# A change to a kernel

A Trainium2 kernel in Tile. Each change is traced through the code before it is run; then its result is given, and at the end why.

## The inputs

From the reference program:

~~~python
D_MODEL = 1024
BATCH = 1
SEQ = 1024
DEPTH = 1
DEC_BATCH = 8
DEC_SEQ = 4
PAST_LEN = 512
PAGE_SIZE = 128
MIX_WIDTH = D_MODEL
ATTN_WIDTH = MIX_WIDTH // 2
SSM_WIDTH = MIX_WIDTH - ATTN_WIDTH
HEAD_DIM = 64
N_HEADS = ATTN_WIDTH // HEAD_DIM
SSM_GROUP = 16
N_GROUPS = SSM_WIDTH // SSM_GROUP
STATE_DIM = 64
D_FF = 4 * D_MODEL
PLE_DIM = 256
Q_BLOCK = 128
IN_WIDTH = 3 * ATTN_WIDTH + N_HEADS + SSM_WIDTH
ALPHA = (2.0 * DEPTH) ** 0.25
BETA = (8.0 * DEPTH) ** -0.25
LN_EPS = 1e-5
FGATE_BIAS = 3.0
DT_MIN = 1e-3
DT_MAX = 1e-1
NEG_INF = -1e30
kernel_name = "fox_s5_parallel_heads_deepnorm_step"
~~~

The reference program's inputs, by name, type and shape:

~~~text
x_prompt: float32 [1, 1024, 1024]
x_sample: float32 [8, 4, 1024]
cache_k: float32 [1, 40, 128, 8, 64]
cache_v: float32 [1, 40, 128, 8, 64]
cache_logf: float32 [1, 40, 128, 8]
state_re: float32 [1, 8, 32, 64]
state_im: float32 [1, 8, 32, 64]
page_table: int32 [8, 4]
p_prompt: float32 [1, 1, 1024, 256]
p_sample: float32 [1, 8, 4, 256]
ln_in_g: float32 [1024]
ln_in_b: float32 [1024]
w_in: float32 [1, 1024, 2056]
b_f: float32 [1, 8]
lam_re: float32 [1, 32, 64]
lam_im: float32 [1, 32, 64]
log_dt: float32 [1, 32]
b_re: float32 [1, 32, 64, 16]
b_im: float32 [1, 32, 64, 16]
c_re: float32 [1, 32, 16, 64]
c_im: float32 [1, 32, 16, 64]
d_skip: float32 [1, 32, 16]
w_glu: float32 [1, 512, 512]
b_glu: float32 [1, 512]
w_out: float32 [1, 1024, 1024]
ln1_g: float32 [1, 1024]
ln1_b: float32 [1, 1024]
w_up: float32 [1, 1024, 4096]
w_down: float32 [1, 4096, 1024]
w_pe: float32 [1, 256, 1024]
w_pg: float32 [1, 1024, 1024]
b_pg: float32 [1, 1024]
ln2_g: float32 [1, 1024]
ln2_b: float32 [1, 1024]
~~~

## The kernel

This version passes the check below. Parts that the changes do not touch are left out, as marked.

~~~python
from contextlib import ExitStack
import numpy as np
import concourse.bass as bass
import concourse.tile as tile
from concourse import mybir
F32 = mybir.dt.float32
F32R = mybir.dt.float32r
I32 = mybir.dt.int32
U32 = mybir.dt.uint32
AF = mybir.ActivationFunctionType
ALU = mybir.AluOpType
AX = mybir.AxisListType
PSUM = bass.MemoryType.PSUM
DRAM = bass.MemoryType.DRAM
D = 1024
T = 1024
NS = 32
NT = T + NS
KD = D // 128
CH = NT // 3
HN = NT // 2
PC = NT // 4
H = 8
HD = 64
AW = 512
L = 8
NC = T // L
CB = NC + 8
NG = 32
GH = 16
FF = 4096
ALPHA = float(2.0 ** 0.25)
EPS = 1e-5
NEG = -1e30
TWO_PI = 6.283185307179586
MAGIC = 12582912.0
# ... lines 37 to 45 left out
    b4, h, q = r // 32, (r // 4) % 8, r % 4
    for half in range(2):
# ... lines 48 to 60 left out
def fox_s5_step(tc, a, o):
    nc = tc.nc
    V, S, G, PE, SY = nc.vector, nc.scalar, nc.gpsimd, nc.tensor, nc.sync
    ctx = ExitStack()
    def pool(name, bufs=1, stack=ctx, side="left", space=None):
        if space is DRAM:
            return stack.enter_context(tc.tile_pool(name=name, bufs=bufs, space=space))
        kw = {} if space is None else {"space": space}
        return stack.enter_context(tc.tile_pool(name=name, bufs=bufs, side=side, reuse_waits="tile", **kw))
    def tt(e, out, x, y, op):
        e.tensor_tensor(out, x, y, op=op)
    def ts(e, out, x, s1, op0, s2=None, op1=None):
        if op1 is None:
            e.tensor_scalar(out, x, s1, None, op0=op0)
        else:
            e.tensor_scalar(out, x, s1, s2, op0=op0, op1=op1)
    def stt(out, x, s, y, op0, op1):
        V.scalar_tensor_tensor(out=out, in0=x, scalar=s, in1=y, op0=op0, op1=op1)
    def f(x):
        return x.bitcast(F32)
    MUL, ADD, SUB, MAX, MIN = ALU.mult, ALU.add, ALU.subtract, ALU.max, ALU.min
# ... lines 82 to 85 left out
    def psum(name, **bufs):
        if cur:
            cur["ctx"].close()
        cur["ctx"] = ExitStack()
        cur["pool"] = pool(name, stack=cur["ctx"], space=PSUM)
        cur["bufs"] = bufs
    def bank2(name, tag="w"):
        return cur["pool"].tile([128, 2, 512], F32, tag=tag, name=name, bufs=cur["bufs"][tag])
    def bank(name="x", tag="b"):
        return cur["pool"].tile([128, 512], F32, tag=tag, name=name, bufs=cur["bufs"][tag])
    psum("psA", w=2, f=4)
    cst = cp.tile([128, OM], F32, name="cst")
    ident = cst[:, IDENT:IDENT + 128]
    hd = dp.tile([NT, D], F32, name="hd")
    qd = dp.tile([2, AW, NT], F32, name="qd")
    kkd = dp.tile([2, AW, NT], F32, name="kkd")
    vd = dp.tile([NT, AW], F32, name="vd")
    mixd = dp.tile([D, NT], F32, name="mixd")
    ud = dp.tile([4, 128, L * CB], F32, name="ud")
    yd = dp.tile([4, 128, L * CB], F32, name="yd")
    kd = dp.tile([NG, GH, 128], F32, name="kd")
    rld = dp.tile([H, T], F32, name="rld")
    cad = dp.tile([H, 8, T], F32, name="cad")
    pfd = dp.tile([8, H, 512], F32, name="pfd")
    lfd = dp.tile([8, H, 4], F32, name="lfd")
    pcd = dp.tile([64, 512], F32, name="pcd")
    w_in = a["w_in"][0]
    tiles = [(i * 128, 128) for i in range(8)] + [(T, NS)]
    mh = cp.tile([128, 1], F32, name="mh")
    V.memset(mh, -0.5)
    def tok_rows(prompt, sample, t0, r):
        return prompt[t0:t0 + r] if t0 < T else sample
    x_p, x_s = a["x_prompt"][0], a["x_sample"].rearrange("b t d -> (b t) d")
    def col128(vec, n, name, p=cp):
        t = p.tile([128, n], F32, name=name)
        SY.dma_start(out=t, in_=vec.rearrange("(k p) -> p k", p=128))
        return t
    def bcast(vec, name, p):
        t = p.tile([128, D], F32, name=name)
        SY.dma_start(out=t, in_=vec.rearrange("(o d) -> o d", o=1).broadcast_to([128, D]))
        return t
    def split(x, hi, lo, e=V):
        S.copy(hi, x)
        tt(e, lo, x, f(hi), SUB)
    def fold(out, ps, p):
        x = p.tile([NS, 512], F32, tag="fold", name="fold", bufs=1)
        S.copy(x, ps[32:64])
        tt(V, out, x, ps[0:32], ADD)
    def newest(engine):
        return [i for i in nc.cur_bb.bb.instructions if i.engine == engine][-1]
    def load_w(ap, nk=8):
        raw = wp.tile([128, nk, 128], F32, tag="raw", name="raw", bufs=2)
        SY.dma_start(out=raw, in_=ap.rearrange("(k p) c -> p k c", p=128))
        hi = wp.tile([128, nk, 128], F32R, tag="whi", name="whi", bufs=2)
        lo = wp.tile([128, nk, 128], F32R, tag="wlo", name="wlo", bufs=2)
        S.copy(hi, raw)
        tt(V, lo, raw, f(hi), SUB)
        return hi, lo
    def mm3(outs, w, x, nk):
        whi, wlo = w
        xhi, xlo = x
        for out, c0, n in outs:
            for k in range(nk):
                for i, (wt, xt) in enumerate(((whi, xhi), (whi, xlo), (wlo, xhi))):
                    PE.matmul(out, lhsT=wt[:, k], rhs=xt[:, k, c0:c0 + n],
                              start=(k == 0 and i == 0), stop=(k == nk - 1 and i == 2))
    def dense(w, x, nk, n=CH, last=CH):
        p2, p1 = bank2("mm2"), bank("mm1")
        mm3([(p2[:, 0, :n], 0, n), (p2[:, 1, :n], n, n), (p1[:, :last], 2 * n, last)], w, x, nk)
        return p2[:, :, :n], p1[:, :last]
    def ln_norm(p, halves, r):
        st = p.tile([128, 2, 6], F32, tag="lnst", name="st", bufs=3)
        for j, x in enumerate(halves):
            V.bn_stats(out=st[:r, j, :], in_=x)
        mv = p.tile([128, 2], F32, tag="lnmv", name="mv", bufs=3)
        V.bn_aggr(out=mv[:r], in_=st[:r])
        rs = p.tile([128, 1], F32, tag="lnrs", name="rs", bufs=3)
        ts(V, rs[:r], mv[:r, 1:2], EPS, ADD)
        tt(G, rs[:r], rs[:r], mh[:r], ALU.pow)
        nb = p.tile([128, 1], F32, tag="lnnb", name="nb", bufs=3)
        stt(nb[:r], mv[:r, 0:1], -1.0, rs[:r], MUL, MUL)
        return nb, rs
    hctx = ExitStack()
    hp = pool("hT", stack=hctx)
    hhi = hp.tile([128, KD, NT], F32R, name="hhi")
    hlo = hp.tile([128, KD, NT], F32R, name="hlo")
    with ExitStack() as st0:
        lp = pool("ln0", stack=st0, side="right")
        def load_x(i):
            t0, r = tiles[i]
            xt = lp.tile([128, D], F32, tag="x", name="xt", bufs=4)
            SY.dma_start(out=xt[:r], in_=tok_rows(x_p, x_s, t0, r))
            return xt
        hts = []
        def prep(i):
            xt = xts[i] if i < len(xts) else load_x(i)
            r = tiles[i][1]
            nb, rs = ln_norm(lp, [xt[:r, :512], xt[:r, 512:]], r)
            ht = lp.tile([128, D], F32, tag="h", name="ht", bufs=3)
            S.activation(out=ht[:r], in_=xt[:r], func=AF.Identity, scale=rs[:r], bias=nb[:r])
            tt(V, ht[:r], ht[:r], g_b[:r], MUL)
            hr = lp.tile([128, D], F32, tag="hr", name="hr", bufs=4)
            tt(G if i else V, hr[:r], ht[:r], b_b[:r], ADD)
            hts.append(hr)
# ... lines 190 to 193 left out
        zero = lp.tile([128, 512], F32R, name="zero")
        G.memset(f(zero), 0.0)
        for _ in range(22):
            PE.matmul(bank("warm", "f"), lhsT=zero[:, 0:128], rhs=zero, start=True, stop=True)
        acts, loads_ = [], []
        wvh = lp.tile([128, KD, AW], F32R, name="wvh")
        wvl = lp.tile([128, KD, AW], F32R, name="wvl")
        prep(0)
        for k in range(0, KD, 2):
            raw = lp.tile([128, 2, AW], F32, tag="rawv", name="rawv", bufs=4)
# ... lines 204 to 206 left out
        for i, (t0, r) in enumerate(tiles):
# ... lines 208 to 218 left out
            if thin:
                xx = lp.tile([128, KD, 2 * NS], F32R, name="xx")
# ... lines 221 to 234 left out
            vs = lp.tile([128, AW], F32, tag="v", name="vs", bufs=2)
# ... lines 236 to 255 left out
    with ExitStack() as st1:
# ... lines 257 to 259 left out
        def bc(x, shape, *axes):
            for ax in axes:
                x = x.unsqueeze(ax)
            return x.broadcast_to(shape)
        def small(name):
            return sc.tile([128, NG], F32, name=name)
        def flip(name="xps"):
            return bank(name, "f")
        lamt = sc.tile([64, 2, 64], F32, name="lamt")
# ... lines 269 to 271 left out
        ps = flip()
        PE.transpose(ps[:, 0:64], lamt.rearrange("g j p -> g (j p)"), ident[0:64, 0:64])
        lam = sc.tile([128, 2, NG], F32, name="lam")
# ... lines 275 to 278 left out
        def exp_acc(x, name):
            n, r, q = small(name + "n"), small(name + "r"), small(name + "q")
            ni = sc.tile([128, NG], I32, name=name + "i")
# ... lines 282 to 300 left out
        def wrap(x, name):
            n, r = small(name + "n"), small(name + "r")
            ts(V, n, x, 1.0 / TWO_PI, MUL, MAGIC, ADD)
            ts(V, n, n, MAGIC, SUB)
            stt(r, n, -C1, x, MUL, ADD)
            stt(r, n, -C2, r, MUL, ADD)
            stt(r, n, -C3, r, MUL, ADD)
            ts(V, r, r, 3.1415925, MIN, -3.1415925, MAX)
            return r
        hpi = sc.tile([128, 1], F32, name="hpi")
# ... lines 311 to 321 left out
        pr = sc.tile([128, 9, NG], F32, name="pr")
        pi = sc.tile([128, 9, NG], F32, name="pi")
# ... lines 324 to 327 left out
        ta = sc.tile([128, 4, NG], F32, name="ta")
# ... lines 329 to 353 left out
        bbr, bbi = (sc.tile(sh, F32, name=n) for n in ("bbr", "bbi"))
        bri = ep.tile([128, 2, NG, GH], F32, tag="e", name="bri")
        bre, bim = bri[:, 0], bri[:, 1]
        tc1 = ep.tile(sh, F32, tag="kt", name="tc1", bufs=1)
# ... lines 358 to 366 left out
        p1, p2 = (sc.tile([128, 9, NG], F32, name=n) for n in ("p1", "p2"))
        q1, q2 = (sc.tile([128, L, NG], F32, name=n) for n in ("q1", "q2"))
# ... lines 369 to 378 left out
        crr, cii = (sc.tile([128, NG, GH], F32, name=n) for n in ("crr", "cii"))
        for dst, nm in ((crr, "c_re"), (cii, "c_im")):
            ct = ep.tile([128, 4, 2, HD], F32, tag="e", name="ct")
# ... lines 382 to 387 left out
        h0 = sc.tile([128, 8, NG], F32, name="h0")
        h0w = sc.tile([128, 8, NG], F32, name="h0w")
        for dst, order in ((h0, ("state_re", "state_im")), (h0w, ("state_im", "state_re"))):
            t = ep.tile([128, 2, 2, HD], F32, tag="e", name="h0t")
# ... lines 392 to 397 left out
        fs = sc.tile([128, 8, NG], F32, name="fs")
        a4 = sc.tile([128, 2, NG], F32, name="a4")
# ... lines 400 to 406 left out
        hlast = sc.tile([128, NG], F32, name="hlast")
# ... lines 408 to 414 left out
        fr, fh, fl_ = (sc.tile([128, 16], F32, name=n) for n in ("fr", "fh_", "fl_"))
        fhr = sc.tile([128, 16], F32R, name="fhr")
        m8p = sc.tile([128, 16], F32, name="m8p")
# ... lines 418 to 426 left out
        def tables(m):
            tcos = sp.tile(sh, F32, tag="tcos", name="tcos")
            tsin = sp.tile(sh, F32, tag="tsin", name="tsin")
            q = slice(4 * m, 4 * m + 4)
            t1, t2 = (sp.tile(sh, F32, tag=n, name=n) for n in ("ra", "rb"))
            tt(V, t1, bc(fh[:, q], sh, 2), bc(iota, sh, 1), MUL)
            tt(V, t2, bc(fl_[:, q], sh, 2), bc(iota, sh, 1), MUL)
            n = sp.tile(sh, F32, tag="rc", name="rn")
# ... lines 435 to 444 left out
        dsk = sc.tile([128, 8], F32, name="dsk")
# ... lines 446 to 449 left out
        def operators(m):
            gs = slice(8 * m, 8 * m + 8)
            def outer(x, y, n):
                xb = x[:, gs].unsqueeze(2).broadcast_to([128, 8, n, GH])
                yb = y[:, :, gs].rearrange("p j g -> p g j").unsqueeze(3).broadcast_to([128, 8, n, GH])
                return xb, yb
            pt_ = sp.tile([128, 8, 9, GH], F32, tag="pts", name="pts", bufs=2)
            tmp = sp.tile([128, 8, 9, GH], F32, tag="cat", name="cat", bufs=1)
# ... lines 458 to 461 left out
            ab = sp.tile([128, 8, L, GH], F32, tag="ab", name="ab", bufs=1)
            abt = sp.tile([128, 8, L, GH], F32, tag="cat", name="abt", bufs=1)
# ... lines 464 to 466 left out
            q_ = sp.tile([128, 8, 128], F32, tag="qt", name="qt", bufs=2)
# ... lines 468 to 473 left out
            bs = sp.tile([128, 8, 32], F32, tag="bs", name="bs")
# ... lines 475 to 484 left out
            ks = sp.tile([128, 2, 128], F32, tag="ks", name="ks", bufs=1)
# ... lines 486 to 491 left out
            tp = sp.tile([128, 8, 128], F32, tag="toep", name="toep", bufs=2)
# ... lines 493 to 497 left out
        def chunks(w):
            for c in range(3):
                ps = bank("mmc", ptag[0])[:, :CH]
                mm3([(ps, c * CH, CH)], w, (hhi, hlo), KD)
                yield c, ps
        u_t = {}
        def project_u(m):
# ... lines 505 to 509 left out
            us = sp.tile([128, L, CB], F32, tag="us", name="us", bufs=1)
# ... lines 511 to 519 left out
            ut = sp.tile([128, 8, CB], F32, tag="ut", name="ut", bufs=2)
# ... lines 521 to 524 left out
        def mixer(m):
            ut, q_, pt_, tp = u_t.pop(m), qt.pop(m), pts.pop(m), toep.pop(m)
            q4 = slice(4 * m, 4 * m + 4)
            xs = sp.tile([128, 4, 2, CB], F32, tag="xs", name="xs")
# ... lines 529 to 540 left out
            xa, xb, ra, rb = (sp.tile(sh, F32, tag=n, name=n) for n in ("xa", "xb", "ra", "rb"))
# ... lines 542 to 547 left out
            rm = sp.tile(sh, F32, tag="rc", name="rm")
# ... lines 549 to 555 left out
            hs = sp.tile([128, 4, 2, NC + 1], F32, tag="hs", name="hs")
            G.memset(hs[:, :, :, 0:1], 0.0)
            ha, hb = (sp.tile(sh, F32, tag=n, name=n) for n in ("ra", "rb"))
            ra, rb = (sp.tile(sh, F32, tag=n, name=n) for n in ("rc", "rd"))
# ... lines 560 to 571 left out
            yg = sp.tile([128, 8, CB], F32, tag="us", name="yg")
# ... lines 573 to 591 left out
        idx = sc.tile([32, 1], I32, name="idx")
        SY.dma_start(out=idx, in_=pt32)
        pf = ep.tile([32, 128, H], F32, tag="e", name="pf")
# ... lines 595 to 597 left out
        pfh = ep.tile([32, H, 128], F32, tag="e", name="pfh")
# ... lines 599 to 601 left out
        c2 = ep.tile([64, 2, 512], F32, tag="e", name="c2")
        SY.dma_start(out=c2[:, 0], in_=pfd.rearrange("b h t -> (b h) t"))
        G.memset(c2[:, 1], 1.0)
        pc = ep.tile([64, 512], F32, tag="e", name="pc")
        V.tensor_tensor_scan(out=pc, data0=c2[:, 1], data1=c2[:, 0], initial=0.0, op0=MUL, op1=ADD)
# ... lines 607 to 611 left out
        rawf = sp.tile([128, KD, H], F32, tag="ra", name="rawf")
        SY.dma_start(out=rawf, in_=w_in[:, 3 * AW:3 * AW + H].rearrange("(k p) c -> p k c", p=128))
        wf = sp.tile([128, KD, 40], F32R, tag="xs", name="wf")
# ... lines 615 to 617 left out
        bf = sc.tile([8, 1], F32, name="bf")
        SY.dma_start(out=bf, in_=a["b_f"].rearrange("o h -> h o"))
        fx = ep.tile([8, 3, CH], F32, tag="e", name="fx")
# ... lines 621 to 629 left out
        ps = flip()
        for i, (t0, r) in enumerate(tiles):
            PE.transpose(ps[:r, i * 8:i * 8 + 8], fxf[:, t0:t0 + r], ident[0:8, 0:8])
        A, B, C, Dd = (sp.tile([128, 72], F32, tag=t, name=n) for n, t in
# ... lines 634 to 649 left out
        lf = ep.tile([8, NT], F32, tag="e", name="lf")
# ... lines 651 to 661 left out
        one = sp.tile([8, T], F32, tag="qt", name="one", bufs=2)
        G.memset(one, 1.0)
        c_ = ep.tile([8, T], F32, tag="e", name="csum")
        V.tensor_tensor_scan(out=c_, data0=one, data1=lf[:, 0:T], initial=0.0, op0=MUL, op1=ADD)
        cx = ep.tile([128, T], F32R, tag="e", name="cx")
# ... lines 667 to 673 left out
        ks_t = cp.tile([128, 4, NS], F32, name="kst")
        qs_t = cp.tile([128, 4, NS], F32, name="qst")
        def project_k(m):
            w = load_w(w_in[:, AW + 128 * m:AW + 128 * (m + 1)])
            ke = ep.tile([128, NT], F32, tag="e", name="ke")
            for c, ps in chunks(w):
                cs_ = slice(c * CH, (c + 1) * CH)
                kh = ep.tile([128, CH], F32R, tag="eh", name="kh")
                kl = ep.tile([128, CH], F32R, tag="el", name="kl")
# ... lines 683 to 689 left out
            for u in range(3):
                p2_ = flip()
                if u < 2:
                    kt = ep.tile([128, 4, 128], F32, tag="kt", name="kt", bufs=1)
# ... lines 694 to 700 left out
                else:
                    kt = ep.tile([NS, 128], F32, tag="kts", name="kts", bufs=1)
                    S.copy(kt, p2_[0:NS, 0:128])
                    SY.dma_start(out=a["o_ks"][:, cs_], in_=kt)
        def project_q(m):
            w = load_w(w_in[:, 128 * m:128 * (m + 1)])
            for c, ps in chunks(w):
                cs_ = slice(c * CH, (c + 1) * CH)
                qh = ep.tile([128, CH], F32R, tag="eh", name="qh")
                ql = ep.tile([128, CH], F32R, tag="el", name="ql")
                S.mul(qh, ps, -0.125)
                stt(ql, ps, -0.125, f(qh), MUL, SUB)
                SY.dma_start(out=qd[0, 128 * m:128 * m + 128, cs_], in_=f(qh))
                SY.dma_start(out=qd[1, 128 * m:128 * m + 128, cs_], in_=f(ql))
            tt(G, qs_t[:, m], f(qh[:, CH - NS:CH]), f(ql[:, CH - NS:CH]), ADD)
        def last_states():
            so = ep.tile([128, 4, 128], F32, tag="kt", name="so", bufs=1)
            ps = flip()
            for u in range(2):
                PE.transpose(ps[:, u * 128:u * 128 + 128], fs[:, 4 * u:4 * u + 4].rearrange("p b g -> p (b g)"), ident)
            PE.transpose(ps[0:NG, 256:384], hlast, ident)
            S.copy(so[:, 0:2].rearrange("p u c -> p (u c)"), ps[:, 0:256])
            S.copy(so[0:NG, 2], ps[0:NG, 256:384])
            for ri, nm in enumerate(("re", "im")):
                cs_ = slice(ri * 64, ri * 64 + 64)
                G.dma_start(out=a["o_s%ss" % nm].rearrange("(u b) g p -> (b g) u p", u=2), in_=so[:, 0:2, cs_])
                G.dma_start(out=a["o_s%sp" % nm], in_=so[0:NG, 2, cs_])
# ... lines 728 to 741 left out
    h1x = pool("h1x", stack=h1ctx, side="right")
    h1p = pool("h1", stack=h1ctx, side="right")
    gp = pool("glu", stack=woctx, side="right")
    def hslot(j):
        return h1p.tile([128, 4 * HN], F32R, tag=f"h{j}", name=f"h{j}")
    def gslot(j, shape, d=F32):
        return gp.tile(shape, d, tag=f"g{j}", name=f"g{j}")
    for j in range(8):
        gslot(j, [128, L * CB if j < 6 else NT if j == 6 else D])
    def slot(j, d=F32R):
        return (h1x, h1b)[j // 2].tile([128, 2 * L * CB], d, tag=f"u{j}", name="u", bufs=1)
    ins_, vs_, rows = {}, {}, {}
    def loads(h):
        hs_ = slice(h * 64, h * 64 + 64)
        qt, kt = (hslot(h % 2 * 2 + j) for j in range(2))
        qa, qb, ka, kb = qt[:, 0:T], qt[0:68, T:2 * T], kt[:, 0:T], kt[0:68, T:2 * T]
        for j in range(2):
            SY.dma_start(out=f(qa[j * 64:j * 64 + 64]), in_=qd[0, hs_, 0:T])
            SY.dma_start(out=f(ka[j * 64:j * 64 + 64]), in_=kkd[j, hs_, 0:T])
        SY.dma_start(out=f(qb[0:64]), in_=qd[1, hs_, 0:T])
        SY.dma_start(out=f(kb[0:64]), in_=kkd[0, hs_, 0:T])
        SY.dma_start(out=f(qb[64:68]), in_=cad[h, 0:4])
        SY.dma_start(out=f(kb[64:68]), in_=cad[h, 4:8])
        ins_[h] = qa, qb, ka, kb
    def vload(h):
        vs_[h] = ap_.tile([128, 8, HD], F32, tag="vr", name="vr")
        SY.dma_start(out=vs_[h], in_=vd[0:T].rearrange("(i p) c -> p i c", p=128)[:, :, h * 64:h * 64 + 64])
    def weights(h):
        qa, qb, ka, kb = ins_.pop(h)
        nm = ap_.tile([128, 8], F32, tag="nm", name="nm")
        for i in range(8):
            W = 128 * (i + 1)
# ... lines 774 to 776 left out
            if nb == 2:
                nm1 = ap_.tile([128, 1], F32, tag="nm1", name="nm1")
            for c in range(nb):
                ps = bank("ss", "s")[:, 0:n]
                for x, y, kk in ((qb, kb, 68), (qa, ka, 128)):
                    PE.matmul(ps, lhsT=x[0:kk, qs_], rhs=y[0:kk, c * n:(c + 1) * n],
# ... lines 783 to 789 left out
            pr_ = ap_.tile([128, 512 * nb], F32, tag=f"row{nb}", name="row", bufs=4)
# ... lines 791 to 793 left out
            rows[h, i] = pr_
            yield
    def values(h):
        hs_ = slice(h * 64, h * 64 + 64)
        vr = vs_.pop(h)
        vv = ap_.tile([128, 8, 2, HD], F32R, tag="vv", name="vv")
        V.tensor_copy(vv[:, :, 0], vr)
        tt(G, vv[:, :, 1], vr, f(vv[:, :, 0]), SUB)
        for u in range(2):
            po = bank("po", "o")
            for j in range(4 * u + 4):
                i0 = max(j, 4 * u)
                n = 512 * (u + 1) - 128 * i0
                t = bank("tw", "t")[:, 0:n]
                for i in range(i0, 4 * u + 4):
                    PE.transpose(t[:, (i - i0) * 128:(i - i0) * 128 + 128], rows[h, i][:, j * 128:j * 128 + 128], ident)
                ph = ap_.tile([128, 512], F32R, tag="ph", name="ph", bufs=3)[:, 0:n]
                pl = ap_.tile([128, 512], F32R, tag="pl", name="pl", bufs=3)[:, 0:n]
                pe = ap_.tile([128, 512], F32, tag="pe", name="pe", bufs=4)[:, 0:n]
                S.copy(pe, t)
                V.tensor_copy(ph, pe)
                tt(G, pl, pe, f(ph), SUB)
                o = po[:, 512 - n:512]
                v = vv[:, j].rearrange("p a d -> p (a d)")
                PE.matmul(o, lhsT=v, rhs=ph, start=(j == 0), stop=False, skip_group_check=True)
                PE.matmul(o, lhsT=v, rhs=pl, start=False, stop=(j == 4 * u + 3), skip_group_check=True)
                yield
            ol = ap_.tile([64, 512], F32, tag="ol", name="ol", bufs=1)
            S.copy(ol, po[64:128])
            oh = ap_.tile([64, 512], F32, tag="oh", name="oh", bufs=1)
            tt(V, oh, po[0:64], ol, ADD)
            SY.dma_start(out=mixd[hs_, u * 512:u * 512 + 512], in_=oh)
    bg, bgt = [], [0.0, 0.0]
    def fill(t):
        bgt[1] += t
        while bg and bgt[0] < bgt[1]:
            x = next(bg[0], None)
            if x is None:
                bg.pop(0)
            else:
                bgt[0] += x
    def sample(bp):
        def page():
            t = bp.tile([128, AW], F32, tag="pg", name="pg", bufs=6)
            i, z = todo.pop(0)
            if z == "cache_k":
                pvs[i] = SY.value_load(idr[0:1, i:i + 1], min_val=0, max_val=a["cache_k"].shape[1] - 1)
            pv = pvs[i] if z == "cache_k" else pvs.pop(i)
            SY.dma_start(out=t, in_=a[z][0][bass.DynSlice(pv, 1)].rearrange("n t h d -> (n t) (h d)"))
            pages.append(t)
        st = slot(0, F32)
        qbd = st[:, 0:1024].rearrange("p (b k c) -> p b k c", b=8, k=4)
        om_c, vsm = st[:, 1024:1536], st[0:NS, 1536:2048]
        SY.dma_start(out=om_c, in_=a["consts"][:, OM:END])
        SY.dma_start(out=vsm, in_=vd[T:NT])
        idr = bp.tile([1, 32], I32, name="idr", bufs=1)
        SY.dma_start(out=idr, in_=pt32.rearrange("n w -> w n"))
        st = slot(1, F32)
        cc, nc_ = st[0:64, 0:516], st[0:64, 516:1032]
        p, pT = st[:, 1032:1548], st[:, 1548:2060].rearrange("p (g c) -> p g c", g=4)
        SY.dma_start(out=cc[:, 0:512], in_=pcd)
        l4 = bp.tile([64, 2, 4], F32, name="l4", bufs=1)
        SY.dma_start(out=l4[:, 0], in_=lfd.rearrange("b h t -> (b h) t"))
        G.memset(l4[:, 1], 1.0)
        V.tensor_tensor_scan(out=cc[:, 512:516], data0=l4[:, 1], data1=l4[:, 0], initial=0.0, op0=MUL, op1=ADD)
        ts(V, cc[:, 512:516], cc[:, 512:516], cc[:, 511:512], ADD)
        ts(V, nc_, cc, -1.0, MUL)
        G.memset(qbd, 0.0)
        for h in range(H):
            e = slice((h % 2) * 64, (h % 2) * 64 + 64)
            ts(G, qbd[e, :, h // 2, 4 * h:4 * h + 4], qs_t[e, h // 2].rearrange("p (b t) -> p b t", t=4), -1.0, MUL, 1.0, MUL)
        oT = bp.tile([128, 4, NS], F32, name="oT", bufs=1)
        pages, pvs = [], {}
        todo = [(16 * half + b4 * 4 + g, z) for half in range(2) for z in ("cache_k", "cache_v")
                for g in range(4) for b4 in range(4)]
        for _ in range(6 - 1):
            page()
        yield 0.0
        for half in range(2):
            sel = cst[0:64, SEL + half * 128:SEL + half * 128 + 128]
            ps = bank("ssm", "f")
            PE.matmul(ps, lhsT=sel, rhs=nc_[:, 0:512], start=True, stop=False, skip_group_check=True)
            for g in range(4):
                kT = slot(2 + g % 2, F32)[:, 0:2048].rearrange("p (a b c) -> p a b c", a=4, b=4)
                for b4 in range(4):
                    kp = pages.pop(0)
                    if todo:
                        page()
                    t = bank("tk", "f").rearrange("p (k c) -> p k c", k=4)
                    for hp_ in range(4):
                        PE.transpose(t[:, hp_], kp[:, hp_ * 128:hp_ * 128 + 128], ident)
                    if b4 % 2:
                        V.tensor_copy(kT[:, b4], t)
                    else:
                        S.copy(kT[:, b4], t)
                    yield 0.45
                for hp_ in range(4):
                    for b4 in range(4):
                        PE.matmul(ps[b4 * 32:b4 * 32 + 32, g * 128:g * 128 + 128], lhsT=qbd[:, half * 4 + b4, hp_],
                                  rhs=kT[:, b4, hp_], start=False, stop=(g == 3 and hp_ == 3),
                                  tile_position=(0, b4 * 32), skip_group_check=True)
                yield 0.95
            pn = bank("ssn", "f")[:, 0:8]
            PE.matmul(pn[:, 4:8], lhsT=sel, rhs=cc[:, 512:516], start=True, stop=False, skip_group_check=True)
            PE.matmul(pn[:, 0:4], lhsT=sel, rhs=nc_[:, 512:516], start=False, stop=False, skip_group_check=True)
            for b4 in range(4):
                rows = slice(b4 * 32, b4 * 32 + 32)
                b = half * 4 + b4
                for hp_ in range(4):
                    last = hp_ == 3 and b4 == 3
                    PE.matmul(pn[rows, 0:4], lhsT=qbd[:, b, hp_], rhs=ks_t[:, hp_, 4 * b:4 * b + 4], start=False,
                              stop=last, tile_position=(0, b4 * 32), skip_group_check=True)
            yield 0.9
            cq = bp.tile([128, 4], F32, tag="cq", name="cq")
            tt(V, cq, pn[:, 4:8], cst[:, QM:QM + 4], MUL)
            cq1 = bp.tile([128, 1], F32, tag="cq1", name="cq1")
            V.tensor_reduce(out=cq1, in_=cq, axis=AX.X, op=ADD)
            ts(V, p[:, 0:512], ps, cq1, ADD)
            stt(p[:, 512:516], pn[:, 0:4], cq1, cst[:, NM:NM + 4], ADD, ADD)
            nm = bp.tile([128, 1], F32, tag="nm", name="nm")
            V.tensor_reduce(out=nm, in_=p, axis=AX.X, op=MAX, negate=True)
            ll = bp.tile([128, 1], F32, tag="ll", name="ll")
            S.activation(out=p, in_=p, func=AF.Exp, bias=nm, accum_out=ll)
            V.reciprocal(ll, ll)
            ts(V, p, p, ll, MUL)
            yield 0.0
            t = bank("tpp", "f")
            for g in range(4):
                PE.transpose(t[:, g * 128:g * 128 + 128], p[:, g * 128:g * 128 + 128], ident)
            S.copy(pT.rearrange("p g c -> p (g c)"), t)
            pe = bp.tile([128, 8, 4], F32, tag="pe", name="pe")
            tt(V, pe, p[:, 512:516].unsqueeze(1).broadcast_to([128, 8, 4]),
               cst[:, BLK + half * 32:BLK + half * 32 + 32].rearrange("p (b t) -> p b t", t=4), MUL)
            t = bank("tpe", "f")
            PE.transpose(t[0:32, 0:128], pe.rearrange("p b t -> p (b t)"), ident)
            pnT = bp.tile([32, 128], F32, tag="pnT", name="pnT")
            S.copy(pnT, t[0:32, 0:128])
            yield 0.6
            po = bank("po", "f")
            for g in range(5):
                vps = [pages.pop(0) for b4 in range(4)] if g < 4 else [vsm] * 4
                for b4 in range(4):
                    rows = slice(b4 * 32, b4 * 32 + 32)
                    PE.matmul(po[rows], lhsT=pT[:, g, rows] if g < 4 else pnT[:, rows], rhs=vps[b4],
                              start=(g == 0), stop=(g == 4), tile_position=(0, b4 * 32), skip_group_check=True)
                for _ in range(4):
                    if todo:
                        page()
                yield 0.95
            om = bp.tile([128, AW], F32, tag="om", name="om", bufs=1)
            tt(V, om, po, om_c, MUL)
            t = bank("tpo", "f")
            for hp_ in range(4):
                PE.matmul(t[:, hp_ * 16:hp_ * 16 + 16], lhsT=om[:, hp_ * 128:hp_ * 128 + 128],
                          rhs=cst[:, OS:OS + 16], start=(hp_ == 0), stop=(hp_ == 3), skip_group_check=True)
            yield 0.3
            S.copy(oT[:, :, half * 16:half * 16 + 16], t[:, 0:64].rearrange("p (k c) -> p k c", k=4))
        SY.dma_start(out=mixd[0:AW, T:NT].rearrange("(k p) c -> p k c", p=128), in_=oT)
    NB = L * CB
    ys = []
    def load_y(m):
        t = gslot(m, [128, NB])
        if m < 3:
            SY.dma_start(out=t, in_=yd[m])
        else:
            for g in range(8):
                SY.dma_start(out=t[g * 16:g * 16 + 16].rearrange("p (l c) -> p l c", l=L),
                             in_=yd[m].rearrange("(l h) (g c) -> g h l c", l=L, g=8)[g])
        ys.append(t)
    def glu():
        def load_g(m):
            raw, hi, lo = (wp.tile([128, 4, 256], d, tag=t, name=t, bufs=2)
                           for t, d in (("raw", F32), ("whi", F32R), ("wlo", F32R)))
            SY.dma_start(out=raw, in_=a["w_glu"][0][:, 256 * m:256 * m + 256].rearrange("(k p) c -> p k c", p=128))
            split(raw, hi, lo, V)
            return hi, lo
        w = [load_g(0), load_g(1)]
        yield 0.0
        y = []
        for m in range(4):
# ... lines 974 to 976 left out
            split(ys[m], *y[m])
            yield 0.0
        for m in range(4):
            hi, lo = (x[:, :, m % 2 * 128:m % 2 * 128 + 128] for x in w[m // 2])
            sg = gslot(4 + m % 2, [128, NB])
            yf = ys[m]
            cuts = ((0, 364), (364, 364), (728, 360))
            pgs = [bank("mmg", t) for t in "ffo"] if m == 0 else [None] * 3
            for k in range(4 if m == 0 else 0):
                for (c0, n), ps in zip(cuts, pgs):
                    for i, (wt, xt) in enumerate(((hi, 0), (hi, 1), (lo, 0))):
                        PE.matmul(ps[:, :n], lhsT=wt[:, k], rhs=y[k][xt][:, c0:c0 + n], start=(k == 0 and i == 0), stop=(k == 3 and i == 2))
                yield 1.39
            for (c0, n), ps in zip(cuts, pgs):
                if m:
                    ps = bank("mmg", "f")
                    for k in range(4):
                        for i, (wt, xt) in enumerate(((hi, 0), (hi, 1), (lo, 0))):
                            PE.matmul(ps[:, :n], lhsT=wt[:, k], rhs=y[k][xt][:, c0:c0 + n], start=(k == 0 and i == 0), stop=(k == 3 and i == 2))
                S.activation(out=sg[:, c0:c0 + n], in_=ps[:, :n], func=AF.Tanh, scale=0.5, bias=bglu[:, m:m + 1])
                yield 1.85 if m else 0.0
            ts(V, sg, sg, 0.5, MUL, 0.5, ADD)
            mo = gslot(6, [128, NT])
# ... lines 1000 to 1002 left out
            tt(V, mo[:, T:NT].rearrange("p (b t) -> p b t", t=4), yv[:, NC:CB, 4:8], sv[:, NC:CB, 4:8], MUL)
            SY.dma_start(out=mixd[AW + 128 * m:AW + 128 * m + 128], in_=mo)
    ahead = (x for h in range(H) for x in weights(h))
    def steps(n):
        for _ in range(n):
            next(ahead, None)
# ... lines 1009 to 1012 left out
    h1b = pool("h1b", stack=h1bctx)
    bp = pool("smp", 2, stack=smctx)
    ap_ = pool("att", 2, stack=actx)
    msk = ap_.tile([128, 512], F32, name="msk", bufs=1)
    G.memset(msk[:, 0:384], 0.0)
    G.tensor_copy(msk[:, 384:512], cst[:, TRI:TRI + 128])
    bg += [glu(), sample(bp)]
    lsum = ap_.tile([128, H, 12], F32, name="lsum", bufs=1)
    fill(1e-3)
    vload(0)
    for i in range(4):
        steps(1)
        fill(5)
        if i == 1:
            loads(1)
    wo = {}
    def load_wo(k, q, e=V):
        if k > 3:
            hi, lo = (gslot(2 * k - 8 + j, [128, D], F32R) for j in range(2))
        else:
            hi, lo = (wop.tile([128, D], F32R, name=f"wo{n}{k}") for n in "hl")
        raw = q.tile([128, D], F32, tag="raw" if q is wp else "z", name="rawo", bufs=2 if q is wp else 3)
        with ExitStack() as st1:
            if k > 3:
                st1.enter_context(tc.issue_after(newest(mybir.EngineType.SP)))
            SY.dma_start(out=raw, in_=a["w_out"][0][k * 128:(k + 1) * 128])
        split(raw, hi, lo, e)
        wo[k] = hi, lo
    mixv = mixd.rearrange("(k p) t -> p k t", p=128)
    mxs, pss, order = {}, {}, [0, 1, 2, 3, 4, 5, 8, 6, 7]
    def load_mx(i):
        mx = wp.tile([128, KD, 128], F32, tag="raw", name="mx", bufs=2)
        t0, r = tiles[i]
        SY.dma_start(out=mx[:, 4:8, :r], in_=mixv[:, 4:8, t0:t0 + r])
        return mx, [wp.tile([128, KD, 128], F32R, tag=t, name=t, bufs=2) for t in ("whi", "wlo")]
    for h in range(H - 1):
# ... lines 1049 to 1052 left out
        for j, _ in enumerate(values(h)):
            if j < 4 or j % 2:
                steps(1)
            fill(.08 if h < 4 else .3)
            if j == 2:
                vload(h + 1)
            if j == 3 and h + 2 < H:
                loads(h + 2)
    vals = values(H - 1)
    for j in range(4):
        next(vals)
        steps(1)
        fill(.3)
    steps(1)
    dv = "p (c n) -> p c n"
    def half(i, k0):
        t0, r = tiles[i]
        if k0:
            if i not in mxs:
                mxs[i] = load_mx(i)
            pss[i] = [bank("pso", t) for t in ("ss", "so")[order.index(i) % 2]]
        mx, (mh_, ml_) = mxs[i]
        ks_ = slice(k0, k0 + 4)
        S.copy(mh_[:, ks_, :r], mx[:, ks_, :r])
        lo = mh_[:, ks_, r:2 * r] if t0 == T else ml_[:, ks_, :r]
        tt(V, lo, mx[:, ks_, :r], f(mh_[:, ks_, :r]), SUB)
        for k in range(k0, k0 + 4):
            for c, ps in enumerate(pss[i]):
                cs_ = slice(c * 512, (c + 1) * 512)
                for j, (x, w) in enumerate(((mh_, wo[k][0]), (mh_, wo[k][1]), (ml_, wo[k][0]))):
                    if t0 == T:
                        if j < 2:
                            n = 2 * r - r * j
                            PE.matmul(ps[:n], lhsT=x[:, k, :n], rhs=w[:, cs_], start=(k == 4 and j == 0), stop=(k == 3),
                                      skip_group_check=True)
                        continue
                    PE.matmul(ps[:r], lhsT=x[:, k, :r], rhs=w[:, cs_], start=(k == 4 and j == 0), stop=(k == 3 and j == 2))
            yield
    rbs = {}
    def load_rb(i, rb=None):
        t0, r = tiles[i]
        if t0 < T:
            rb = wop.tile([128, 4, 128], F32, tag="rb", name="rb", bufs=2) if rb is None else rb
            rbs[i] = rb
            for j in range(2):
                SY.dma_start(out=rb[j * 64:j * 64 + 64, :, :r],
                             in_=rld.rearrange("(k j) t -> j k t", j=2)[j:j + 1, :, t0:t0 + r].broadcast_to([64, 4, r]))
    def load_at(i):
        t0, r = tiles[i]
        mx = mxs[i][0]
        SY.dma_start(out=mx[:, 0:4, :r], in_=mixv[:, 0:4, t0:t0 + r])
        if t0 < T:
            rb = rbs.pop(i)
            tt(V, mx[:, 0:4, :r], mx[:, 0:4, :r], rb[:, :, :r], MUL)
    rl = ap_.tile([128, 512], F32, tag="pe", name="rl", bufs=4)[:, 0:8 * H].rearrange("p (h i) -> p h i", h=H)
    tt(V, lsum[:, :, 4:8], lsum[:, :, 4:8], lsum[:, :, 8:12], ADD)
    V.reciprocal(rl, lsum[:, :, 0:8])
    t = bank("trl", "t")[0:64, 0:128]
    PE.transpose(t, rl.rearrange("p h i -> p (h i)"), ident)
    rlt = ap_.tile([128, 512], F32, tag="pe", name="rlt", bufs=4)[0:64, 0:128]
    S.copy(rlt, t)
    SY.dma_start(out=rld.rearrange("h (i c) -> (h i) c", c=128), in_=rlt)
    for i in range(2):
        load_rb(i, ap_.tile([128, 512], F32, tag="row1", name="rb", bufs=4).rearrange("p (k n) -> p k n", k=4))
    ssm = (x for i in range(2) for x in half(i, 4))
    for j, _ in enumerate(vals):
        if j % 2:
# ... lines 1120 to 1128 left out
    for _ in ssm:
# ... lines 1130 to 1134 left out
    def gate(w, th, tag):
        pss = []
        for c in range(2):
            ps = bank("mmg", tag)[:, 0:PC]
            for k in range(KD):
                xh, xl = (x[:, k % 4, c * PC:(c + 1) * PC] for x in ub[k // 4, th])
                for n, (wt, xt) in enumerate(((w[0], xh), (w[0], xl), (w[1], xh))):
                    PE.matmul(ps, lhsT=wt[:, k], rhs=xt, start=(k == 0 and n == 0), stop=(k == KD - 1 and n == 2))
            pss.append(ps)
        return pss
    def finish():
        z, t0, r = pend.pop(0)
        u_ = op.tile([128, KD, 128], F32, tag="u", name="u", bufs=1)
# ... lines 1148 to 1165 left out
    for n, i in enumerate(order):
        t0, r = tiles[i]
        ht = op.tile([128, D], F32, tag="ht", name="ht")
# ... lines 1169 to 1175 left out
        for _ in half(i, 0):
# ... lines 1177 to 1181 left out
        z = op.tile([128, D], F32, tag="z", name="z", bufs=3)
        for c, ps in enumerate(pss.pop(i)):
# ... lines 1184 to 1200 left out
    accd = [dp.tile([128, NT], F32, name=f"accd{i}") for i in range(KD)]
    gd = [dp.tile([128, 7 if i < FF // 512 - 1 else 4, 2, HN], F32, name=f"gd{i}") for i in range(FF // 512)]
    tctx = ExitStack()
    tp_ = pool("comb", stack=tctx, side="right")
    tb = {j: [tp_.tile([128, 4, HN], F32R, name=f"t{n}{j}") for n in "hl"] for j in (3, 0, 1, 2)}
    with ExitStack() as st1:
        pp = pool("gate", stack=st1)
        def load_we(m):
            raw, hi, lo = (pp.tile([128, 2, 128], d, tag=n, name=n, bufs=2) for n, d in (("wer", F32), ("weh", F32R), ("wel", F32R)))
            SY.dma_start(out=raw, in_=a["w_pe"][0][:, 128 * m:128 * m + 128].rearrange("(k p) c -> p k c", p=128))
            split(raw, hi, lo)
            return hi, lo
        pet = [pp.tile([128, 2, NT], F32R, name=f"pet{n}") for n in "hl"]
        def embed():
            praw = [wp.tile([128, 4, 256], F32, tag="raw", name="praw", bufs=2) for j in range(2)]
            ps_ = pp.tile([NS, 256], F32, name="ps_")
# ... lines 1217 to 1227 left out
        for m in range(8):
            w = load_w(a["w_pg"][0][:, 128 * m:128 * m + 128]) if m > 1 else wg[m]
            if m < 4:
                x, y = [pp.tile([128, 2, HN], F32, tag=f"x{j}", name="x") for j in range(2)]
            sg = pp.tile([128, NT], F32, tag="sg", name="sgp", bufs=2)
# ... lines 1233 to 1243 left out
            h1 = pp.tile([128, 2, HN], F32, tag="h1", name="h1t", bufs=1)
# ... lines 1245 to 1263 left out
    def sums(p, x11, x12, x21, x22, n):
        s1, s2, s3, s4 = (p.tile([128, 4 if p is up_ else n, 128], F32, tag=f"s{j}", name="s")[:, 0:n] for j in range(4))
        tt(G, s1, x21, x22, ADD)
        tt(G, s2, s1, x11, SUB)
        tt(G, s3, x11, x21, SUB)
        tt(G, s4, x12, s2, SUB)
        return s1, s2, s3, s4
    def ring(p, x, n, bufs, e=V):
        x_ = p.tile([128, 2, 4 if p is up_ else n, 128], F32R, tag="a", name="a", bufs=bufs)[:, :, 0:n]
        split(x, x_[:, 0], x_[:, 1], e)
        return x_[:, 0], x_[:, 1]
    def wraw():
        return (wp.tile([128, 8, 128], d, tag=t, name=t, bufs=2)
                for t, d in (("raw", F32), ("whi", F32R), ("wlo", F32R)))
    def product(ps, w, x, n, start):
        for k in range(n):
            for j, (wt, xt) in enumerate(((w[0], x[0]), (w[0], x[1]), (w[1], x[0]))):
                for p in range(2):
                    PE.matmul(ps[:, p, :PC], lhsT=wt[:, k], rhs=xt[:, k, p * PC:(p + 1) * PC],
                              start=(start and k == 0 and j == 0), stop=(k == n - 1 and j == 2), skip_group_check=True)
    psum("psU", a=1, c=1, b=2)
    xs_ = (ub[0, 0], tb[1], ub[1, 0], tb[0], tb[2], ub[1, 1], tb[3])
    NP_ = FF // 256
    NG_ = NP_ // 2
# ... lines 1288 to 1290 left out
    def xslot():
        n = (6, 7, 0, 1, 8, 9, 2, 3, 10, 11, 4, 5)[gn[0] % 12]
        gn[0] += 1
        return dn.tile([128, 2, 2, HN], F32R, tag=f"x{n}", name="x")
    def put(gr, c):
        xx = xslot()
        SY.dma_start(out=f(xx[:, 1]), in_=gd[gr][:, c])
        yield
        S.copy(xx[:, 0], f(xx[:, 1]))
        tt(V, xx[:, 1], f(xx[:, 1]), f(xx[:, 0]), SUB)
        yield xx[:, 0], xx[:, 1]
    PO = (P1, P2, P3, P5, P7, P6, P4)
    def q(x, fh, dh):
        return x.rearrange("p (f k h) c -> p f k h c", f=2, k=2)[:, fh, :, dh]
    def dload(gr, m, w=None):
        raw, hi, lo = w or wraw()
        for j, z in enumerate((2 * gr, 2 * gr + NP_)):
            for dh in range(2):
                d0 = (4 * dh + m) * 128
                SY.dma_start(out=q(raw, j, dh),
                             in_=a["w_down"][0][z * 128:z * 128 + 256, d0:d0 + 128].rearrange("(k p) c -> p k c", p=128))
        return raw, hi, lo
    def accload(m):
        for u in range(2):
            SY.dma_start(out=pacc[m][:, P2 + 2 * u:P4 + 2 * u], in_=accd[m + 4 * u].rearrange("p (a n) -> p a n", a=2))
    def dsums(p, w, bufs, ss=None):
        raw, hi, lo = w
        if ss is None:
            ss = sums(p, q(raw, 0, 0), q(raw, 1, 0), q(raw, 0, 1), q(raw, 1, 1), 2)
        s4, s1, s3, s2 = (ring(p, ss[j], 2, bufs, G) for j in (3, 0, 2, 1))
        x11, x12, x22 = ((q(hi, fh, dh), q(lo, fh, dh)) for fh, dh in ((0, 0), (1, 0), (1, 1)))
        return (P1, x11), (P2, x12), (P3, s4), (P5, s1), (P7, s3), (P6, s2), (P4, x22)
    with ExitStack() as st1:
        up_ = pool("up", stack=st1)
        up_.tile([128, 4, HN], F32, tag="e4", name="e4")
        for _ in range(2):
            up_.tile([128, KD, 128], F32, tag="raw", name="raw1", bufs=2)
        for n in ("p1", "p5", "u2", "v"):
            up_.tile([128, HN], F32, tag=n, name=n)
        for j in range(4):
            up_.tile([128, 4, 128], F32, tag=f"s{j}", name="s")
        for _ in range(5):
            up_.tile([128, 2, 4, 128], F32R, tag="a", name="a", bufs=5)
        for i in range(NP_):
            r0, hi, lo = wraw()
            p1, p5, u2, v = (up_.tile([128, HN], F32, tag=n, name=n) for n in ("p1", "p5", "u2", "v"))
            c4, e4 = (up_.tile([128, 4, HN], F32, tag=n, name=n) for n in ("c4", "e4"))
            r1 = up_.tile([128, KD, 128], F32, tag="raw", name="raw1", bufs=2)
# ... lines 1339 to 1349 left out
            def pv_(x):
                return x.rearrange("p (a n) -> p a n", a=2)
# ... lines 1352 to 1401 left out
            pacc[0] = dn.tile([128, 4 * L * CB], F32, name="pacc0")[:, 0:8 * HN].rearrange("p (j n) -> p j n", j=8)
            for n in range(12):
                dn.tile([128, 2, 2, HN], F32R, tag=f"x{n}", name="x")
# ... lines 1405 to 1430 left out
    pacc.update({m: pap.tile([128, 8, HN], F32, name=f"pacc{m}") for m in (1, 2, 3)})
    acc = [pacc[m % 4][:, P2 + m // 4 * 2:P4 + m // 4 * 2].rearrange("p a n -> p (a n)") for m in range(KD)]
    def combine(m):
        x = pacc[m]
        for n, (o, z) in enumerate(((P6, P1), (P2, P1), (P3, P5), (P7, P6), (P3, P6), (P4, P7), (P8, P5), (P8, P7))):
            tt((V, G, G, V, V, V, G, G)[n], x[:, o], x[:, o], x[:, z], ADD)
    def combine_dma(m, step):
        x = pacc[m]
        for o, z in (((P6, P1), (P2, P1), (P3, P5), (P8, P5)), ((P7, P6), (P3, P6)), ((P4, P7), (P8, P7)))[step]:
            G.dma_start(out=x[:, o], in_=x[:, z], accum_op=ADD)
# ... lines 1441 to 1493 left out
        raw, hi, lo = dload(NG_ - 1, m, w) if m else wn
# ... lines 1495 to 1497 left out
    with ExitStack() as st1:
# ... lines 1499 to 1504 left out
        for c0, c1, ts_ in ((792, NT, (7, 8)), (HN, 792, (5, 6)), (256, HN, (2, 3, 4)), (0, 256, (0, 1))):
            th = c0 // HN
            pst = [bank2("psf") for i in ts_]
            st = [lp.tile([128, 2, 6], F32, tag=f"st{n}", name="st") for n in range(len(ts_))]
            def transposes(k):
                for i, ps, x in zip(ts_, pst, st):
                    t0, r = tiles[i]
                    PE.transpose(ps[:r, k // 4, (k % 4) * 128:(k % 4) * 128 + 128], acc[k][:, t0:t0 + r], ident)
                    if k % 4 == 3:
                        V.bn_stats(out=x[:r, k // 4, :], in_=ps[:r, k // 4])
# ... lines 1515 to 1538 left out
            for i, x in zip(ts_, st):
                r = tiles[i][1]
                mv, rs, nb = (lp.tile([128, n], F32, tag=f"{t}{i % 3}", name=t) for t, n in (("mv", 2), ("rs", 1), ("nb", 1)))
# ... lines 1542 to 1561 left out
                    def affine(z=z, o=o, r=r):
                        for h in range(2):
                            d = slice(512 * h, 512 * h + 512)
                            tt(V, z[:r, d], z[:r, d], g_b[:r, d], MUL)
                            tt(G, z[:r, d], z[:r, d], b_b[:r, d], ADD)
                        SY.dma_start(out=o, in_=z[:r])
# ... lines 1568 to 1585 left out
_INS = ["x_prompt", "x_sample", "cache_k", "cache_v", "cache_logf", "state_re", "state_im", "page_table",
# ... lines 1587 to 1589 left out
_OUTS = [("o_yp", (T, D), (1, T, D)), ("o_ys", (NS, D), (8, 4, D)),
# ... lines 1591 to 1594 left out
def kernel(**inputs):
# ... lines 1596 to 1599 left out
    for name in _INS + ["consts"]:
# ... lines 1601 to 1604 left out
        a[name] = nc.dram_tensor(f"in_{name}_dram", x.shape, mybir.dt.from_np(x.dtype), kind="ExternalInput").ap()
    for name, shape, _ in _OUTS:
        a[name] = nc.dram_tensor(f"out_{name}_dram", shape, F32, kind="ExternalOutput").ap()
# ... lines 1608 to 1612 left out
~~~

## The check

Each version is built for the chip and then run in the instruction-level simulator with its race detector on. The run must end, and the outputs must be finite and agree with the reference within bounds. A version can fail by a data race, a semaphore race, a deadlock, NaN or inf, wrong values, a read of memory that it has not written, or a refusal by the build. The simulator fills memory that was never written with NaN and refuses most reads of bytes that still belong to an earlier tile. Tile gives a tile its slot at its first write; tiles of one tag take their slots in the order in which the code first writes them, while other ready work may be reordered; a deadlock over slots is found when the kernel is built.

## Change 1, to the kernel above

~~~diff
--- before.py
+++ after.py
@@ -832,9 +832,10 @@
                 bg.pop(0)
             else:
                 bgt[0] += x
+    NPG = 7
     def sample(bp):
         def page():
-            t = bp.tile([128, AW], F32, tag="pg", name="pg", bufs=6)
+            t = bp.tile([128, AW], F32, tag="pg", name="pg", bufs=NPG)
             i, z = todo.pop(0)
             if z == "cache_k":
                 pvs[i] = SY.value_load(idr[0:1, i:i + 1], min_val=0, max_val=a["cache_k"].shape[1] - 1)
@@ -866,7 +867,7 @@
         pages, pvs = [], {}
         todo = [(16 * half + b4 * 4 + g, z) for half in range(2) for z in ("cache_k", "cache_v")
                 for g in range(4) for b4 in range(4)]
-        for _ in range(6 - 1):
+        for _ in range(NPG - 1):
             page()
         yield 0.0
         for half in range(2):
@@ -888,7 +889,7 @@
                         S.copy(kT[:, b4], t)
                     yield 0.45
                 for hp_ in range(4):
-                    for b4 in range(4):
+                    for b4 in reversed(range(4)):
                         PE.matmul(ps[b4 * 32:b4 * 32 + 32, g * 128:g * 128 + 128], lhsT=qbd[:, half * 4 + b4, hp_],
                                   rhs=kT[:, b4, hp_], start=False, stop=(g == 3 and hp_ == 3),
                                   tile_position=(0, b4 * 32), skip_group_check=True)
@@ -932,15 +933,15 @@
             po = bank("po", "f")
             for g in range(5):
                 vps = [pages.pop(0) for b4 in range(4)] if g < 4 else [vsm] * 4
-                for b4 in range(4):
+                for b4 in reversed(range(4)):
                     rows = slice(b4 * 32, b4 * 32 + 32)
                     PE.matmul(po[rows], lhsT=pT[:, g, rows] if g < 4 else pnT[:, rows], rhs=vps[b4],
                               start=(g == 0), stop=(g == 4), tile_position=(0, b4 * 32), skip_group_check=True)
                 for _ in range(4):
                     if todo:
                         page()
-                yield 0.95
-            om = bp.tile([128, AW], F32, tag="om", name="om", bufs=1)
+                yield 1.9
+            om = bp.tile([128, AW], F32, tag="pg", name="om", bufs=NPG)
             tt(V, om, po, om_c, MUL)
             t = bank("tpo", "f")
             for hp_ in range(4):
@@ -1053,7 +1054,7 @@
         for j, _ in enumerate(values(h)):
             if j < 4 or j % 2:
                 steps(1)
-            fill(.08 if h < 4 else .3)
+            fill(.5 if h < 4 else .7)
             if j == 2:
                 vload(h + 1)
             if j == 3 and h + 2 < H:
@@ -1062,7 +1063,7 @@
     for j in range(4):
         next(vals)
         steps(1)
-        fill(.3)
+        fill(.7)
     steps(1)
     dv = "p (c n) -> p c n"
     def half(i, k0):
~~~

### Trace

1. The hunks, in order.
- Hunk 1: `NPG = 7`; tag `pg` in pool `bp` goes from 6 to 7 slots of [128, 512] F32.
- Hunk 2: the prefetch issues `NPG - 1` = 6 pages instead of 5.
- Hunk 3: the score matmuls into PSUM `ps` (tag `f`) run b4 = 3, 2, 1, 0.
- Hunk 4: the PV matmuls into `po` (tag `f`) run b4 reversed; the yield becomes 1.9; `om` moves from its own tag `om` (1 slot) to tag `pg` (7 slots).
- Hunks 5 and 6: the `fill` amounts grow (.08/.3 to .5/.7, and .3 to .7), which moves where `glu` and `sample` are traced among the attention steps.

2. Space. A page takes 512 × 4 = 2048 bytes per partition. Before: `pg` 6 × 2048 plus `om` 1 × 2048 = 14336. After: 7 × 2048 = 14336. The pool `smp` keeps its size.

3. The page ring in the K phase. `todo` holds 64 pages: 0–15 K of half 0, 16–31 V of half 0, 32–47 K of half 1, 48–63 V of half 1. The prefetch writes pages 0–5. Each trip does `kp = pages.pop(0)`, then `page()`, then the transposes of `kp`.
- Trip 0 pops 0 and writes 6. Live: 0–6, seven tiles in seven slots.
- Trip 1 pops 1 and writes 7, which needs the slot of page 0. The transposes of page 0 were traced in trip 0.
- Trip 15 pops 15 and writes 21. Queue afterwards: 16–21.

Each new page needs only a slot whose readers are already traced, so this phase closes.

4. The V phase of half 0.
- g = 0 pops 16–19, runs the matmuls, then writes 22–25. One slot is free (page 15's) and 16–19 free after the matmuls. Queue: 20–25.
- g = 1: queue 24–29. g = 2: queue 28–33. g = 3 pops 28–31 and writes 34–37; queue 32–37.
- g = 4 pops nothing (`[vsm] * 4`), yet `for _ in range(4): if todo: page()` still runs. It writes 38, 39, 40 and 41. Queue: 32–41, ten pages.

Ten queued pages disagree with seven slots, and the passing code has the same excess: nine pages (32–40) against six slots. How does it pass? The excess DMAs wait for a slot. Page 38 needs the slot of page 32, whose readers are the `PE.transpose(t[:, hp_], kp[...])` of half 1, traced later. Nothing those transposes need waits on the stalled pages, because `om` had its own tag and its own slot. That resolves the count for the old code.

5. Does `om` under tag `pg` get a slot? After the change, pages 32–37 hold six slots and page 38 takes the seventh, once pages 28–31 have been read. Pages 39, 40 and 41 wait for the release of pages 32, 33 and 34. The first write of `om` is `tt(V, om, po, om_c, MUL)`, traced after the DMA of page 41. Tiles of one tag are first written in code order, so `om` follows 41 and needs a fourth release, that of page 35. So `om` of half 0 can be written only after all transposes of pages 32–35 have run, which is the whole g = 0 of half 1.

6. Can those transposes run before `om` is written? The PSUM tiles of tag `f` are first written in this code order: `po` (half 0), `tpo`, `ssm` (half 1), then `tk` four times for pages 32–35.
- The first write of `tpo` is `PE.matmul(t[:, hp_ * 16:...], lhsT=om[:, ...], ...)`, which reads `om`.
- The first write of `tk` for page 32 is its transpose. By the tag-order rule it comes after the first write of `tpo`, since both are `bank(..., "f")`.
- Page 32 is released only when that transpose has read it.

The chain is: `om` waits for page 39's write (tag order on `pg`); page 39 waits for page 32's release; that waits for the `tk` transpose; that waits for the `tpo` write (tag order on `f`); that waits for `om`. The cycle is closed, whatever the number of `f` banks.

7. The same point by bank count. The `psum(...)` call for the attention phase is left out, so the number of `f` slots is unknown. `po` stays live until `om` is written, because `tt(V, om, po, ...)` is its only reader. That adds pressure but step 6 does not depend on it. Had g = 4 issued no pages, six queued pages plus `om` would fit seven slots exactly; the four extra `page()` calls at g = 4 remove that margin.

8. Half 1, for completeness. The queue starts with ten pages; the K phase pops 32–47 and writes 42–57. V: g = 0 writes 58–61, g = 1 writes 62 and 63, then `todo` is empty. At g = 4 no page is live, so the second `om` would find a slot. Only half 0 holds the cycle.

9. Reversed score matmuls. The bank was opened by `PE.matmul(ps, lhsT=sel, ..., start=True)` over 128 partitions and 512 columns, which sets every written-bit. All later matmuls have `start=False` and add into their own quadrant `b4 * 32`. `hp_` stays the outer loop, so each element sees the same order of additions. All four `kT[:, b4]` copies are traced before these reads.

10. Reversed PV matmuls. Each `po[rows]` write has `start=(g == 0)`. The Trainium skill, PSUM — Partial Sum Buffer, states that a first matmul clears bits only in the bank's quadrants that it writes, and that groups in different quadrants are independent. Each b4 owns one quadrant, so the order among them changes no value. `vps[b4]` still pairs with `pT[:, g, rows]` by index.

11. The `fill` amounts and the yield of 1.9. These move trace positions only. `bg` still runs `glu()` to its end before `sample`, since `fill` takes `bg[0]` alone. `glu` reads `ys[m]` and takes a bank of tag `o` at m = 0; the `load_y` calls and parts of `glu` are left out, so an earlier `glu` cannot be judged from the printed lines. The fill up to the first four steps of the last head grows to 20 + 48 × .5 + 36 × .7 + 2.8 = 72, assuming 12 yields per head (4 + 8). No placement changes the order inside `sample`, so the cycle of step 6 stays under any of them.

12. Weighing. Space is unchanged, and both reversed loops are closed by quadrant independence. The `fill` change carries an unjudged possibility in left-out lines. The slot cycle among `om`, page 39, the `tk` transpose of page 32 and `tpo` follows from the printed lines and the tag-order rule on every schedule. Such a cycle is found at build, before any simulated access. The forecast is a deadlock over the `pg` slots at the end of half 0.

Verdict before the run: it deadlocks (chance of passing: 7 in 100).

### Result

The version deadlocked.

~~~text
DeadlockException: Deadlock detected!
Tile pg_4883 (needed by I-4893, InstDMACopy from kernel.py::843) is waiting for a slot of tag 'pg' (without tag= or offset=, a tile's tag is its name) of pool 'smp' (bufs=7); all of that tag's slots are held by pg_4657, pg_4668, pg_4759, pg_4770, pg_4781, pg_4792, pg_4872.
Tile ht_7119 (needed by I-7120, InstDMACopy from kernel.py::1170) is waiting for a slot of tag 'ht' (without tag= or offset=, a tile's tag is its name) of pool 'out' (bufs=2); all of that tag's slots are held by ht_6917, ht_7017.
Tile u_6682 (needed by I-6915, InstTensorCopy from kernel.py::1165) is waiting for a slot of tag 'u0' of pool 'h1x' (bufs=1); all of that tag's slots are held by u_3536.
Tile u_6994 (needed by I-7000, InstActivation from kernel.py::1158) is waiting for a slot of tag 'u' (without tag= or offset=, a tile's tag is its name) of pool 'out' (bufs=1); all of that tag's slots are held by u_6890.
Tile pso_7023 (needed by I-7027, InstMatmult from kernel.py::1090) is waiting for a slot of tag 's' of pool 'psB' (bufs=3); all of that tag's slots are held by pso_6829, pso_6830, pso_6923.
Tile raw_7190 (needed by I-7191, InstDMACopy from kernel.py::138) is waiting for a slot of tag 'raw' (without tag= or offset=, a tile's tag is its name) of pool 'wts' (bufs=2); all of that tag's slots are held by mx_6825, raw_7184.
Tile whi_7186 (needed by I-7188, InstTensorCopy from kernel.py::141) is waiting for a slot of tag 'whi' (without tag= or offset=, a tile's tag is its name) of pool 'wts' (bufs=2); all of that tag's slots are held by whi_6827, whi_7021.
If the tiles on a line above must be live at the same time, raise bufs= for their tag or give some of them another tag.
  line 1609, in kernel: with tile.TileContext(nc, schedule_with_timeline_sim=True) as tc:
~~~

## Trying a fix

Steps 4 to 6 found it. `pg_4883`, written at line 843, is page 39; its holders are pages 32, 33 (`pg_4657`, `pg_4668`), 34 to 37 (`pg_4759` to `pg_4792`) and 38 (`pg_4872`). The repair tried here keeps g = 4 from issuing pages ahead of `om`.

~~~diff
--- before.py
+++ after.py
@@ -939,5 +939,5 @@
                               start=(g == 0), stop=(g == 4), tile_position=(0, b4 * 32), skip_group_check=True)
                 for _ in range(4):
-                    if todo:
+                    if todo and g < 4:
                         page()
                 yield 1.9
~~~

Half 0 now ends with pages 32 to 37 queued, so `om` takes the seventh slot. Page 38 follows it in half 1 and needs only a slot whose readers are already traced. Half 1 queues 48 to 53 after its K phase, and its V phase writes 54 to 63 by g = 2, so every pop finds a page. Pool size is unchanged. The remaining risk is the larger `fill` amounts, which move work around left-out lines. Chance of passing: 86 in 100.

The patched version passed the check.

The run confirms that, with no `page()` at g = 4, the build and the simulated run end; the patched version was not run on a chip. The patch cures the fault. It gives up the pages issued at g = 4 of half 0 and keeps the rest of the change. Another place to mend is `om`, which could take its own tag and slot again, at 2048 more bytes per partition or one page slot fewer; neither form was run.

## Why change 1 failed

The rule is Tile's, stated with the check: tiles of one tag are first written in code order, each taking its slot at that write. A tile moved into a ring therefore waits behind every earlier write of that tag, including prefetches whose slots come free only through work that depends on the moved tile. Before the change, `tag="om"` with `bufs=1` kept `om` out of the page order, so stalled pages could not hold it up.

On a chip. The build stops while the instructions are being ordered, so no program exists and nothing reaches a chip.

The trace in hindsight. Steps 4 to 6 decided it, and they hold. The last sentence of step 7 already pointed at the repair: six queued pages plus `om` fit seven slots.

Step 6's edge through tag `f` rests on the tag-order rule, and the message does not print it. Steps 7 and 11 left open what depends on left-out lines: the `psum(...)` call, the `load_y` calls and parts of `glu`. The patched version keeps the `fill` amounts, `yield 1.9` and both reversed loops, so under this check none of these is a second fault.

To carry over. When a tile is moved into the tag of a prefetch ring, count the tiles of that tag that are written before it in code order and whose readers are traced after it, including prefetch calls on trips that pop nothing. If they fill `bufs` and their readers depend on the moved tile, through data or through the write order of another tag (here `f`), the build deadlocks.
